# A change to a kernel

A Trainium2 kernel in Tile. Each change is traced through the code before it is run; then its result is given, and at the end why.

## The inputs

From the reference program:

~~~python
D_MODEL = 1024
BATCH = 1
SEQ = 1024
DEPTH = 2
CHUNK = 64
Q_BLOCK = 128
N_EVEN = (DEPTH + 1) // 2
N_ODD = DEPTH // 2
MLA_HEADS = 8
MLA_Q_LORA = 384
MLA_KV_LORA = 256
MLA_NOPE = 64
MLA_ROPE = 32
MLA_V = 64
SB_HEADS = 8
SB_HEAD_DIM = 64
SB_W = SB_HEADS * SB_HEAD_DIM
AB_WIDTH = MLA_HEADS * MLA_V + SB_W
AB_IN = MLA_Q_LORA + MLA_KV_LORA + MLA_ROPE + 3 * SB_W + AB_WIDTH
DIFF_HEADS = 8
DIFF_HEAD_DIM = 64
DIFF_QK = DIFF_HEADS * 2 * DIFF_HEAD_DIM
DIFF_WIDTH = DIFF_HEADS * 2 * DIFF_HEAD_DIM
DIFF_IN = 2 * DIFF_QK + 2 * DIFF_WIDTH
REL_BUCKETS = 32
REL_MAX_DIST = 128
ROPE_THETA = 10000.0
NORM_EPS = 1e-6
SUBLN_EPS = 1e-5
NEG_INF = -1e30
kernel_name = 'hybrid_mla_stickbreak_diffattn_encoder'
_drawn_inputs = setup_inputs
def setup_inputs(seed: int = 0) -> dict:
    key = jax.random.key(seed)
    ks = jax.random.split(key, 24)
    nrm = lambda k, shape, s: jax.random.normal(k, shape, jnp.float32) * s
    D = D_MODEL
    return {
        'x': nrm(ks[0], (BATCH, SEQ, D), 1.0),
        'c': nrm(ks[1], (BATCH, D), 1.0),
        'pos_offset': (jax.random.randint(ks[2], (BATCH,), 0, 64) * CHUNK).astype(jnp.int32),
        'rel_bias_table': nrm(ks[3], (REL_BUCKETS, DIFF_HEADS), 0.5),
        'ada_w': nrm(ks[4], (DEPTH, D, 3 * D), D ** -0.5),
        'ada_b': nrm(ks[5], (DEPTH, 3 * D), 0.01),
        'norm_g': 1.0 + nrm(ks[6], (DEPTH, D), 0.01),
        'final_g': 1.0 + nrm(ks[7], (D,), 0.01),
        'ab_w_in': nrm(ks[8], (N_EVEN, D, AB_IN), D ** -0.5),
        'ab_q_norm_g': 1.0 + nrm(ks[9], (N_EVEN, MLA_Q_LORA), 0.01),
        'ab_kv_norm_g': 1.0 + nrm(ks[10], (N_EVEN, MLA_KV_LORA), 0.01),
        'ab_w_uq': nrm(ks[11], (N_EVEN, MLA_Q_LORA, MLA_HEADS * (MLA_NOPE + MLA_ROPE)), MLA_Q_LORA ** -0.5),
        'ab_w_ukv': nrm(ks[12], (N_EVEN, MLA_KV_LORA, MLA_HEADS * (MLA_NOPE + MLA_V)), MLA_KV_LORA ** -0.5),
        'ab_w_out': nrm(ks[13], (N_EVEN, AB_WIDTH, D), AB_WIDTH ** -0.5),
        'dif_w_in': nrm(ks[14], (N_ODD, D, DIFF_IN), D ** -0.5),
        'dif_lam_q1': nrm(ks[15], (N_ODD, DIFF_HEAD_DIM), 0.1),
        'dif_lam_k1': nrm(ks[16], (N_ODD, DIFF_HEAD_DIM), 0.1),
        'dif_lam_q2': nrm(ks[17], (N_ODD, DIFF_HEAD_DIM), 0.1),
        'dif_lam_k2': nrm(ks[18], (N_ODD, DIFF_HEAD_DIM), 0.1),
        'dif_subln_g': 1.0 + nrm(ks[19], (N_ODD, 2 * DIFF_HEAD_DIM), 0.01),
        'dif_w_out': nrm(ks[20], (N_ODD, DIFF_WIDTH, D), DIFF_WIDTH ** -0.5),
    }
def setup_inputs(seed=0):
    import zlib
    import numpy as np
    out = dict(_drawn_inputs(seed))
    spreads = {}
    factors = {'ada_b': 4.59,
     'norm_g': 8.0,
     'final_g': 34.347,
     'ab_q_norm_g': 8.0,
     'ab_kv_norm_g': 8.0,
     'dif_lam_q1': 4.693,
     'dif_lam_k1': 6.304,
     'dif_lam_q2': 4.985,
     'dif_lam_k2': 8.0,
     'dif_subln_g': 64.0,
     'rel_bias_table': 3.043}
    for name, (base, spread) in spreads.items():
        noise = np.random.default_rng([zlib.crc32(name.encode()), seed]).standard_normal(out[name].shape)
        drawn = base * np.exp(spread * noise) if base else spread * noise
        out[name] = __import__('jax').numpy.asarray(drawn.astype(out[name].dtype))
    for name, factor in factors.items():
        out[name] = (out[name] * factor).astype(out[name].dtype)
    return out
~~~

## The kernel

This version passes the check below. Parts that the changes do not touch are left out, as marked.

~~~python
import math
from contextlib import ExitStack
import numpy as np
import concourse.bass as bass
import concourse.tile as tile
from concourse import mybir
from concourse.masks import make_identity
from concourse._compat import with_exitstack
F32 = mybir.dt.float32
F32R = mybir.dt.float32r
BF16 = mybir.dt.bfloat16
I32 = mybir.dt.int32
AF = mybir.ActivationFunctionType
ALU = mybir.AluOpType
AX = mybir.AxisListType
PSUM = bass.MemoryType.PSUM
DRAM = bass.MemoryType.DRAM
P = 128
D = 1024
S = 1024
KC = D // P
NT = S // P
NB_AB = 22
NEG = -1e30
ORDER = (4, 0, 5, 1, 6, 2, 7, 3)
LAM_INIT = 0.8 - 0.6 * math.exp(-0.3)
NREL = 1152
NZB = 4
VB0 = 2
EH = "pool"
EL = "pool"
N_FILL = (3, 3, 3, 3, 2, 2, 4, 4)
QB1 = 3
N_AHEAD = ((0, "vs", 1), (1, "zt", 2), (4, "w_st", 2), (5, "w_st", 2))
SC = "avavavvv"
LOK = lambda k, g: k in (0, 7)
WLO = ("vec", "pool")
PT1 = 3
ZB1 = 2
INV_FREQ = (
# ... lines 41 to 45 left out
BUCKET_STARTS = (
# ... lines 47 to 51 left out
def _two_pi_parts():
    rest = 2.0 * math.pi
    parts = []
    for _ in range(3):
        m, e = math.frexp(rest)
        part = math.ldexp(math.floor(m * 1024.0) / 1024.0, e)
        parts.append(part)
        rest -= part
    parts.append(rest)
    return parts
@with_exitstack
def kernel_body(ctx, tc, a, out):
    nc = tc.nc
    mm = nc.tensor.matmul
    def dma(dst, src):
        dst = dst.bitcast(F32) if dst.dtype == F32R else dst
        src = src.bitcast(F32) if src.dtype == F32R else src
        return nc.sync.dma_start(dst, src)
    const = ctx.enter_context(tc.tile_pool(name="const", bufs=1))
    wpool = ctx.enter_context(tc.tile_pool(name="wpool", bufs=2))
    rpool = ctx.enter_context(tc.tile_pool(name="rpool", bufs=16))
    dram = ctx.enter_context(tc.tile_pool(name="dram", bufs=1, space=DRAM))
    ps_s = ctx.enter_context(tc.tile_pool(name="ps_s", bufs=3, space=PSUM))
    ps_t = ctx.enter_context(tc.tile_pool(name="ps_t", bufs=2, space=PSUM))
    ps_v = ctx.enter_context(tc.tile_pool(name="ps_v", bufs=1, space=PSUM))
    ps_d = ctx.enter_context(tc.tile_pool(name="ps_d", bufs=2, space=PSUM))
    def res(name, dt=F32R):
        return rpool.tile([P, S], dt, name=name, tag="res")
    def s_bank():
        return ps_s.tile([P, 512], F32, name="sc", tag="sc")
    def t_bank():
        return ps_t.tile([P, 512], F32, name="tr", tag="tr")
    def v_bank():
        return ps_v.tile([P, 512], F32, name="pv", tag="pv")
    def d_bank():
        return ps_d.tile([P, 512], F32, name="psd", tag="psd")
    zs_d = dram.tile([4, P, S], F32, name="zs_d")
    yh_d = [dram.tile([8, P, S], F32, name=f"yh{i}_d") for i in range(2)]
    yl_d = [dram.tile([8, P, S], F32, name=f"yl{i}_d") for i in range(2)]
    cqh_d = dram.tile([3, P, S], F32, name="cqh_d")
    cql_d = dram.tile([3, P, S], F32, name="cql_d")
    ckh_d = dram.tile([2, P, S], F32, name="ckh_d")
    ckl_d = dram.tile([2, P, S], F32, name="ckl_d")
    tq_d = dram.tile([2, P, S], F32, name="tq_d")
    rq_d = dram.tile([NT, P], F32, name="rq_d")
    rkv_d = dram.tile([NT, P], F32, name="rkv_d")
    krot_d = dram.tile([P, S], F32, name="krot_d")
    xp_d = dram.tile([S, D], F32, name="xp_d")
    x1_d = dram.tile([S, D], F32, name="x1_d")
    rel_r = dram.tile([8, NREL], F32, name="rel_r")
    rel_d = dram.tile([8, 24, NREL], F32, name="rel_d")
    rin_d = dram.tile([8, NT, P], F32, name="rin_d")
    rst_d = dram.tile([8, NT, P], F32, name="rst_d")
    gate_d = dram.tile([2, D], F32, name="gate_d")
    smalls = const.tile([P, 82], F32, name="smalls")
# ... lines 107 to 109 left out
    identf = const.tile([P, P], F32, name="identf")
    make_identity(nc, identf)
    identb = const.tile([P, P], BF16, name="identb")
    make_identity(nc, identb)
    ones_sq = const.tile([P, P], F32, name="ones_sq")
    nc.gpsimd.memset(ones_sq, 1.0)
    ones = ones_sq[:, 0:1]
    mask_sb = const.tile([P, P], BF16, name="mask_sb")
# ... lines 118 to 120 left out
    mask_ch = const.tile([P, P], BF16, name="mask_ch")
    nc.gpsimd.memset(mask_ch, 0.0)
    nc.gpsimd.memset(mask_ch[0:64, 64:128], NEG)
    modc = [const.tile([P, 16], F32, name=f"modc{i}") for i in range(2)]
    gsc = [const.tile([P, 8], F32, name=f"gsc{i}") for i in range(2)]
    c_act = const.tile([P, 8], F32, name="c_act")
    neglam = const.tile([P, 1], F32, name="neglam")
    subgl = const.tile([P, 1], F32, name="subgl")
    def sub(eng, out_, x_, y_):
        return (nc.vector if eng == "vec" else nc.gpsimd).tensor_tensor(out_, x_, y_, op=ALU.subtract)
    def split(hi, lo, src, eng_hi="act", eng_lo="vec"):
        if eng_hi == "act":
            nc.scalar.copy(hi, src)
        else:
            (nc.vector if eng_hi == "vec" else nc.gpsimd).tensor_copy(hi, src)
        return sub(eng_lo, lo, src, hi.bitcast(F32))
    def wprep(src, n=1024, eng_hi="act", eng_lo="pool", alloc=None):
        st = wpool.tile([P, 1024], F32, name="w_st", tag="w_st")
        dma(st[:, :n], src)
        alloc = alloc or (lambda name: wpool.tile([P, 1024], F32R, name=name, tag=name))
        hi, lo = alloc("w_hi"), alloc("w_lo")
        split(hi[:, :n], lo[:, :n], st[:, :n], eng_hi, eng_lo)
        return hi[:, :n], lo[:, :n]
    def mm3(ps, sh, sl, mh, ml, start, stop):
        mm(ps, sh, mh, start=start, stop=False)
        mm(ps, sh, ml, start=False, stop=False)
        mm(ps, sl, mh, start=False, stop=stop)
    def dense_fm(w, rhs, evac, bank=None):
        wh, wl = (t.rearrange("p (k c) -> p k c", c=P) for t in w)
        nk = len(rhs)
        for half in range(2):
            ps = (bank or d_bank)()
            sl = slice(half * 512, half * 512 + 512)
            for k in range(nk):
                mm3(ps, wh[:, k, :], wl[:, k, :], rhs[k][0][:, sl], rhs[k][1][:, sl], k == 0, k == nk - 1)
            evac(ps, half, sl)
    def rstd_cols(pool, ss, n, scale, eps, name, extra=None):
        h, r, t = (pool.tile([P, n], F32, name=name + x, tag=name + x, bufs=2) for x in "hrt")
        if extra is None:
            nc.vector.tensor_scalar(h, ss, scale, eps, op0=ALU.mult, op1=ALU.add)
        else:
            nc.vector.scalar_tensor_tensor(t, extra, eps, extra, op0=ALU.mult, op1=ALU.mult)
            nc.vector.scalar_tensor_tensor(h, ss, scale, t, op0=ALU.mult, op1=ALU.add)
        ri = r.bitcast(I32)
        nc.vector.tensor_scalar(ri, h.bitcast(I32), 1, None, op0=ALU.logical_shift_right)
        nc.vector.tensor_scalar(ri, ri, -1, 0x5F3759DF, op0=ALU.mult, op1=ALU.add)
        nc.vector.tensor_scalar(h, h, -0.5, None, op0=ALU.mult)
        for _ in range(3):
            nc.vector.tensor_mul(t, r, r)
            nc.vector.tensor_mul(t, t, h)
            nc.vector.scalar_tensor_tensor(r, t, 1.5, r, op0=ALU.add, op1=ALU.mult)
        return r
    def row_out(pool, cols, n, dst, bank):
        tr = bank()
        nc.tensor.transpose(tr[0:n, 0:P], cols, identf)
        row = pool.tile([16, P], F32, name="row", tag="row", bufs=2)
        nc.vector.tensor_copy(row[0:n], tr[0:n, 0:P])
        dma(dst, row[0:n])
    def row_bc(src, n):
        o = src.rearrange("(o t) p -> o (t p)", o=1)
        if src.shape[0] == NT:
            return o.to_broadcast([n, S])
        return o.rearrange("o (b x) -> o b x", b=2).to_broadcast([n, 2, 256])
    def cols_bc(dg, cols, bank):
        ps = bank()
        for n in range(4):
            sl = slice(n * P, n * P + P)
            nc.vector.tensor_scalar(dg[:, sl], identf, cols[:, n:n + 1], None, op0=ALU.mult)
            mm(ps[:, sl], ones_sq, dg[:, sl], start=True, stop=True)
        return ps
    def row_sums(tile_of, nt, bank):
        ps = bank()
        for t in range(nt):
            mm(ps[:, t:t + 1], tile_of(t), ones, start=True, stop=True)
        return ps[:, 0:nt]
    def modulate(pool, hT, layer, k, sl, src, eng_hi, eng_lo):
        hf = pool.tile([P, 512], F32, name="hf", tag="hf", bufs=3)
        nc.scalar.activation(hf, src, AF.Identity, scale=gsc[layer][:, k:k + 1], bias=modc[layer][:, k:k + 1])
        return split(hT[k][0][:, sl], hT[k][1][:, sl], hf, eng_hi, eng_lo)
    def mod_finish(layer):
        nc.vector.tensor_scalar(gsc[layer], modc[layer][:, 8:16], 1.0, None, op0=ALU.add)
        nc.vector.tensor_mul(gsc[layer], gsc[layer], ng[:, layer * 8:layer * 8 + 8])
    def z_evac(z, func, scale):
        def evac(ps, half, sl):
            nc.scalar.activation(z[:, sl], ps, func, scale=scale)
            if func == AF.Sigmoid:
                nc.vector.tensor_mul(z[:, sl], z[:, sl], ps)
            else:
                nc.vector.scalar_tensor_tensor(z[:, sl], z[:, sl], 1.0, ps, op0=ALU.add, op1=ALU.mult)
        return evac
    def v_evac(vs, scale=None):
        def evac(ps, half, sl):
            if scale is None:
                nc.scalar.copy(vs[:, sl], ps)
            else:
                nc.vector.tensor_mul(vs[:, sl], ps, scale[:, sl])
        return evac
    def v_rows(vs, hi, lo, n):
        for g in range(2):
            tr = t_bank()
            for j in range(4):
                nc.tensor.transpose(tr[:, j * P:(j + 1) * P], vs[:, (4 * g + j) * P:(4 * g + j + 1) * P], identf)
            src = tr.rearrange("p (t e d) -> p t e d", t=4, e=n)
            nc.scalar.copy(hi(g), src)
            sub("vec", lo(g), src, hi(g).bitcast(F32))
    def v_pair(vs, vt):
        v_rows(vs, lambda g: vt[:, 4 * g:4 * g + 4, 0::3, :], lambda g: vt[:, 4 * g:4 * g + 4, 1:3, :], 2)
    def pieces(i):
        L = P * (i + 1)
        if i < 4:
            return [(0, L, max(256, L))]
        return [(0, 512, 512), (512, L - 512, max(256, L - 512))]
    def scores(i, pairs, mask):
        q = slice(i * P, i * P + P)
        got = []
        for lo_, n, nn in pieces(i):
            ps = s_bank()
            diag = mask is not None and lo_ <= i * P < lo_ + n
            for m, (st, mv) in enumerate(pairs):
                mm(ps[:, :nn], st[:, q], mv[:, lo_:lo_ + nn], start=m == 0, stop=not diag and m == len(pairs) - 1)
            if diag:
                mm(ps[:, i * P - lo_:i * P - lo_ + P], identb, mask, start=False, stop=True)
            got.append((ps[:, :n], slice(lo_, lo_ + n)))
        return got
    def transpose_chunk(c, pa, pb):
        tiles = []
        for j in range(c + 1):
            tr = t_bank()
            lo_ = 0 if j < c else P
            if j < c:
                nc.tensor.transpose(tr[:, 0:P], pa[:, (2 * j + 1) * P:(2 * j + 2) * P], identf)
            nc.tensor.transpose(tr[:, P:256], pb[:, (2 * j + 1) * P:(2 * j + 2) * P], identf)
            nc.tensor.transpose(tr[:, 256:384], pa[:, 2 * j * P:(2 * j + 1) * P], identf)
            nc.tensor.transpose(tr[:, 384:512], pb[:, 2 * j * P:(2 * j + 1) * P], identf)
            th = pools["pt"].tile([P, 512], F32R, name="pt_h", tag="pt_h")
            tl = pools["pt"].tile([P, 512], F32R, name="pt_l", tag="pt_l")
            if j == c:
                nc.gpsimd.memset(th[:, 0:P].bitcast(F32), 0.0)
                nc.gpsimd.memset(tl[:, 0:P].bitcast(F32), 0.0)
            split(th[:, lo_:], tl[:, lo_:], tr[:, lo_:], "act", "vec")
            tiles.append((th, tl))
        return tiles
    def pv_chunk(dst, tiles, passes):
        n = len(tiles)
        for j, tt in enumerate(tiles):
            for m in range(2):
                kb = 2 * j + 1 - m
                ps_ = passes(kb)
                for x, (st, w) in enumerate(ps_):
                    mm(dst, st, tt[w][:, m * 256:m * 256 + 256],
                       start=j == 0 and m == 0 and x == 0,
                       stop=j == n - 1 and m == 1 and x == len(ps_) - 1)
    def run_heads(weights_fn, passes, done, mid=None):
        pt = {}
        pv = None
        for idx, i in enumerate(ORDER):
            pt[i] = weights_fn(i)
            if mid is not None and idx in (3, 7):
                mid(idx // 4)
            if idx in (2, 3, 6, 7):
                c = i // 2
                b = 0 if c < 2 else 1
                if idx in (2, 6):
                    pv = v_bank()
                tiles = transpose_chunk(c, pt[2 * c], pt[2 * c + 1])
                pv_chunk(pv[:, b * 256:b * 256 + 256], tiles, passes)
                if idx in (3, 7):
                    done(pv, 0 if idx == 3 else 1)
    def w_tile(i):
        if i < 4:
            return pools["pw"].tile([P, 512], F32, name="f0", tag="f0", bufs=2)
        return pools["pw"].tile([P, 1024], F32, name="g0", tag="g0", bufs=3)
    def u_tile(i):
        if i < 4:
            return pools["pu"].tile([P, 514], F32, name="f1", tag="f1", bufs=2)
        return pools["pu"].tile([P, 1026], F32, name="g1", tag="g1", bufs=2)
    def qk_dense(w, hT, b_t, bank=None):
        a_t = pools["qk"].tile([P, S], F32R, name="qk_a", tag="qk_a")
        k_t = pools["qk"].tile([P, S], F32R, name="qk_k", tag="qk_k")
        def evac(ps, half, sl):
            split(a_t[:, sl], k_t[:, sl], ps, "act", "vec")
        dense_fm(w, hT, evac, bank)
        dma(b_t[0:64], k_t[0:64])
        dma(k_t[0:64], a_t[64:128])
        dma(a_t[64:128], a_t[0:64])
        return a_t, b_t, k_t
    def zero_lo(n, pool):
        ts = [pool.tile([P, S], F32R, name=f"qk_b{j}", tag=f"qk_b{j}", bufs=1) for j in range(n)]
        for t_ in ts:
            nc.gpsimd.memset(t_[64:128].bitcast(F32), 0.0)
        return ts
    def half_passes(vt, e):
        st = lambda kb: vt[:, kb, 2 * e:2 * e + 2, :].rearrange("p s d -> p (s d)")
        return lambda kb: [(st(kb), 0), (st(kb), 1)]
    def par_view(ap, par):
        return ap.rearrange("p (b c x) -> p c b x", b=2, c=2)[:, par]
    def halves(ap):
        return ap.rearrange("p (b x) -> p b x", b=2)
    def col(i):
        return (i // 2) % 2 * 4 + i // 4 * 2 + i % 2
    def put_y(layer, blk, par, y, keep, pool, tag_h, tag_l, bufs):
        if keep is not None:
            split(halves(keep[par][0]), halves(keep[par][1]), y, "act", "vec")
            return
        yh = pool.tile([P, 512], F32R, name="yh", tag=tag_h, bufs=bufs)
        yl = pool.tile([P, 512], F32R, name="yl", tag=tag_l, bufs=bufs)
        split(halves(yh), halves(yl), y, "act", "pool")
        dma(par_view(yh_d[layer][blk], par), halves(yh))
        dma(par_view(yl_d[layer][blk], par), halves(yl))
    def keep_y():
        return [(pools["qk"].tile([P, S], F32R, name="y_h", tag="qk_a")[:, :512],
                 pools["qk"].tile([P, S], F32R, name="y_l", tag="qk_k")[:, :512]) for _ in range(2)]
    def finish_half(pool, pv, par, e, ot):
        mine = slice(0, 64) if e == 0 else slice(64, 128)
        other = slice(64, 128) if e == 0 else slice(0, 64)
        cp = pool.tile([P, 512], F32, name="cp", tag="cp", bufs=1)
        nc.scalar.copy(cp[mine], pv[other])
        nc.vector.tensor_tensor(par_view(ot, par)[mine], halves(pv)[mine], halves(cp)[mine], op=ALU.add)
    def load_wo(layer, half, f2s, alloc, gate, eng):
        wo = {}
        for f2 in f2s:
            st = wpool.tile([P, 1024], F32, name="w_st", tag="w_st")
            dma(st, a[f"wo{layer}"][half, f2])
            st2 = st.rearrange("p (x c) -> p x c", x=2)
            for x in range(2):
                eng.tensor_tensor(st2[:, x], st2[:, x], gate, op=ALU.mult)
            hi = alloc(f"wo{layer}{half}h{f2}")
            lo = alloc(f"wo{layer}{half}l{f2}")
            split(hi, lo, st, "act", "pool")
            for x in range(2):
                wo[2 * f2 + x] = (hi[:, x * 512:x * 512 + 512], lo[:, x * 512:x * 512 + 512])
        return wo
    def load_y(layer, t, f0, n, pool=None):
        yt = []
        for src, nm in ((yh_d[layer], "hi"), (yl_d[layer], "lo")):
            if pool is None:
                y_ = wpool.tile([P, 1024], F32R, name="w_" + nm, tag="w_" + nm)
            else:
                y_ = pool.tile([P, 4 * P], F32R, name="y_" + nm, tag="y_" + nm, bufs=2)
            y_ = y_.rearrange("p (f c) -> p f c", c=P)[:, :n, :]
            dma(y_, src[f0:f0 + n, :, t * P:t * P + P].rearrange("f p c -> p f c"))
            yt.append(y_)
        return {f0 + j: (yt[0][:, j, :], yt[1][:, j, :]) for j in range(n)}
    def rows_of(y2, t, f):
        o = col(t) % 4 * P
        return {f: tuple(y_[:, o:o + P] for y_ in y2[col(t) // 4])}
    def cycle_bank():
        cyc[0] += 1
        return (s_bank, s_bank, s_bank, d_bank, d_bank)[cyc[0] % 5]()
    def out_half(ys, wo, fs, x_, xr, bank):
        ps = bank()
        for n, f in enumerate(fs):
            mm3(ps, ys[f][0], ys[f][1], wo[f][0], wo[f][1], n == 0, n == len(fs) - 1)
        nc.vector.tensor_tensor(x_, ps, xr, op=ALU.add)
    def load_gate(pool, layer, half):
        g = pool.tile([P, 512], F32, name="gate", tag="gate", bufs=1)
        dma(g, gate_d[layer:layer + 1, half * 512:half * 512 + 512].to_broadcast([P, 512]))
        return g
    def ada_sweep(pool, src, acc):
        for kk in range(KC):
            st = pool.tile([P, 2048], F32, name="ada_st", tag="ld", bufs=NLD)
            src(st, slice(kk * P, (kk + 1) * P))
            for q in range(4):
                s_, a_ = (t[:, q * 512:q * 512 + 512] for t in (st, acc))
                if kk == 0:
                    nc.vector.tensor_scalar(a_, s_, c_act[:, 0:1], None, op0=ALU.mult)
                else:
                    nc.vector.scalar_tensor_tensor(a_, s_, c_act[:, kk:kk + 1], a_, op0=ALU.mult, op1=ALU.add)
            yield kk
    def ada_cols(dst, bias, acc):
        ps = t_bank()
        for n in range(16):
            mm(ps[:, n:n + 1], acc[:, n * P:n * P + P], ones, start=True, stop=True)
        nc.vector.tensor_tensor(dst.rearrange("p (i n) -> p i n", n=8), ps[:, 0:16].rearrange("p (i n) -> p i n", n=8), bias, op=ALU.add)
    pools = {}
    cyc = [0]
    NLD = 6
    X_TAGS = [("lsq0", 1), ("lsq1", 1), ("lsq2", 1), ("zb", 2), ("zb", 2), ("lat_h", 2), ("lat_h", 2), ("lat_l", 2)]
    hT = [(res(f"h0h{k}"), res(f"h0l{k}")) for k in range(KC)]
    with tc.tile_pool(name="a0", bufs=1, reuse_waits="tile") as a0:
        sgc = a0.tile([P, 8], F32, name="sgc")
# ... lines 402 to 404 left out
        def ada_load(k):
            ada_st[k] = a0.tile([P, KC, 256], F32, name="ada_st", tag="ld", bufs=NLD)
            dma(ada_st[k].rearrange("p r c -> p (r c)"), a["ada_k"][k])
            return ada_st[k]
        xts = []
        junka = a0.tile([P, 2, D], F32, name="junka", tag="acc")
        for g in range(2):
            ss = a0.tile([P, 4], F32, name="ss", tag="ss", bufs=2)
            for j in range(4):
                t = 4 * g + j
                tag, bufs = X_TAGS[t]
                xt = a0.tile([P, D], F32, name="xt", tag=tag, bufs=bufs)
                dma(xt, a["x"][t * P:t * P + P, :])
                if j % 2:
                    junk = a0.tile([P, D], F32, name="junk", tag="junk")
# ... lines 420 to 433 left out
        def ada_block(k):
            st = ada_st[k] if k in ada_st else ada_load(k)
            ac = a0.tile([P, 256], F32, name="ack", tag="ack", bufs=2)
# ... lines 437 to 453 left out
        w3 = a0.tile([P, 2, 1024], F32R, name="w3", tag="acc")
# ... lines 455 to 464 left out
        w4 = a0.tile([P, 2, 1024], F32R, name="w4", tag="ld", bufs=NLD)
        wk = [wprep(a["w0"][19], alloc=lambda name: w4[:, 0 if name == "w_hi" else 1, :])]
        tab = a0.tile([32, 8], F32, name="tab")
        dma(tab, a["tab"])
        rows = a0.tile([8, NREL], F32, name="rows", tag="junk")
        for s3 in range(3):
            cl = slice(s3 * 384, s3 * 384 + 384)
            oh = a0.tile([32, 512], F32, name="oh", tag="hf", bufs=3)
# ... lines 473 to 477 left out
        def ada_rest():
            def src(st, r):
                dma(st[:, 0:1024], a["ada_w"][0, r, 2048:3072])
                dma(st[:, 1024:2048], a["ada_w"][1, r, 2048:3072])
            bias = adab.rearrange("p (i n) -> p i n", n=8)
            for n in range(2):
                acc = a0.tile([P, 2048], F32, name="acc", tag="acc")
                yield from ada_sweep(a0, src if n == 0 else lambda st, r: dma(st, a["ada_w"][1, r, 0:2048]), acc)
                if n == 0:
                    gt = a0.tile([P, 16], F32, name="gt")
# ... lines 488 to 492 left out
        def more(n):
            with tc.issue_after(ready.ins), tc.issue_after(behind.ins):
                for _ in range(n):
                    next(rest, None)
        def latent(nblk, w_first, gain, hi_d, lo_d, row_d, banks=None):
            tags = [("lsq0", 1), ("lsq1", 1), ("lsq2", 1)] if banks else [("zb", 2)] * 2
            sq = [a0.tile([P, S], F32, name="lsq", tag=tag, bufs=bufs) for tag, bufs in tags]
            for b in range(nblk):
                lh = a0.tile([P, S], F32R, name="lat_h", tag="lat_h", bufs=2)
                ll = a0.tile([P, S], F32R, name="lat_l", tag="lat_l", bufs=2)
                def evac(ps, half, sl):
                    nc.scalar.activation(sq[b][:, sl], ps, AF.Square)
                    nc.scalar.activation(lh[:, sl], ps, AF.Copy, scale=gain[:, b:b + 1])
                    nc.vector.scalar_tensor_tensor(ll[:, sl], ps, gain[:, b:b + 1], lh[:, sl].bitcast(F32),
                                                   op0=ALU.mult, op1=ALU.subtract)
# ... lines 508 to 520 left out
        krt = a0.tile([P, S], F32, name="krt", tag="lat_h", bufs=2)
        def kr_evac(ps, half, sl):
            nc.vector.tensor_mul(krt[:, sl], ps, cs[:, sl])
        behind = latent(3, 16, qg, cqh_d, cql_d, rq_d, first)
        with tc.issue_after(ready.ins):
            pos_i = a0.tile([P, 1], I32, name="pos_i")
            dma(pos_i, a["pos"].to_broadcast([P, 1]))
            pos_f = a0.tile([P, 1], F32, name="pos_f")
            nc.vector.tensor_copy(pos_f, pos_i)
            ar = a0.tile([P, S], F32, name="ar", tag="ld", bufs=NLD)
            dma(ar, a["arange"].to_broadcast([P, S]))
            cs = a0.tile([P, S], F32, name="cs", tag="cs")
            nred = a0.tile([P, S], F32, name="nred", tag="junk")
# ... lines 534 to 542 left out
            lamt = a0.tile([P, 4, 64], F32, name="lamt", tag="ld", bufs=NLD)
            dma(lamt.rearrange("p n d -> p (n d)"), a["lam"].to_broadcast([P, 256]))
            lj = a0.tile([P, 2, 64], F32, name="lj")
            nc.vector.tensor_mul(lj, lamt[:, 0::2, :], lamt[:, 1::2, :])
            le = a0.tile([P, 2], F32, name="le")
# ... lines 548 to 552 left out
        rqb = a0.tile([P, S], F32, name="rqb", tag="lsq2", bufs=1)
# ... lines 554 to 556 left out
        te = a0.tile([P, S], F32, name="te", tag="lsq0")
# ... lines 558 to 560 left out
        to = a0.tile([P, S], F32, name="to", tag="lsq1")
# ... lines 562 to 566 left out
        krc = a0.tile([P, S], F32, name="krc", tag="lat_l", bufs=2)
# ... lines 568 to 575 left out
        for b in range(NZB):
            z = a0.tile([P, S], F32, name="zb", tag="zb", bufs=2)
# ... lines 578 to 583 left out
    enter = lambda st, name, bufs, side="left": st.enter_context(
        tc.tile_pool(name=name, bufs=bufs, side=side, reuse_waits="tile"))
# ... lines 586 to 590 left out
    yp = enter(atb, "yp0", 2)
    mp = enter(atb, "mp", 1)
# ... lines 593 to 595 left out
    def v_tiles():
        vs = yp.tile([P, S], F32, name="vs", tag="vs", bufs=1)
        vt = yp.tile([P, NT, 4, 64], F32R, name="vt", tag="vt", bufs=VB0)
        return vs, vt
    qb = zero_lo(2, zp)
    for pr in range(4):
        ot = yp.tile([P, S], F32, name="ot", tag="ot", bufs=1)
        vs, vt = v_tiles()
# ... lines 604 to 606 left out
        zt = zp.tile([P, S], F32, name="zt", tag="zt")
        for e in range(2):
            a_t, b_t, k_t = qk[e]
            def sb_weights(i):
                L = P * (i + 1)
                u, w = u_tile(i), w_tile(i)
                nc.gpsimd.memset(u[:, L:L + 1], 1.0)
                for ps, sl in scores(i, [(a_t, k_t), (b_t, k_t)], mask_sb):
                    nc.scalar.activation(u[:, sl], ps, AF.Sigmoid, scale=-0.125)
                    nc.scalar.activation(w[:, sl], ps, AF.Sigmoid, scale=0.125)
                ur = u[:, 0:L][:, ::-1]
                nc.vector.tensor_tensor_scan(ur, ur, ur, 1.0, op0=ALU.mult, op1=ALU.bypass)
                nc.vector.tensor_mul(w[:, :L], w[:, :L], u[:, 1:L + 1])
                return w
            run_heads(sb_weights, half_passes(vt, e), lambda pv, par: finish_half(yp, pv, par, e, ot))
            if e == 0:
                qk.append(qk_dense(wprep(a["w0"][2 * pr + 1]), hT, qb[1]))
                dense_fm(wprep(a["w0"][8 + pr]), hT, z_evac(zt, AF.Sigmoid, 1.0))
        if pr < 4 - NZB:
            zm = zp.tile([P, S], F32, name="zt", tag="zt")
            dense_fm(wprep(a["w0"][12 + NZB + pr]), hT, z_evac(zm, AF.Sigmoid, 1.0))
            dma(zs_d[NZB + pr], zm)
        nc.gpsimd.tensor_mul(ot, ot, zt)
        for par in range(2):
            put_y(0, 4 + pr, par, par_view(ot, par), None, yp, "yh", "yl", 1)
    sbp.close()
    mla = ExitStack()
# ... lines 634 to 641 left out
    rkv = mp.tile([P, S], F32, name="rkv")
    dma(rkv, row_bc(rkv_d, P))
    for b in range(3):
        cq.append((res(f"cqh{b}"), res(f"cql{b}")))
# ... lines 646 to 650 left out
    kst = [(res(f"ksh{e}"), res(f"ksl{e}")) for e in range(2)]
    rr = (slice(64, 128), slice(0, 64))
    nr = (slice(0, 64), slice(64, 128))
    for half in range(2):
        sl = slice(half * 512, half * 512 + 512)
        kr_t = mp.tile([P, 512], F32, name="kr_t", tag="mq_f", bufs=2)
        dma(kr_t, krot_d[:, sl])
        for e in range(2):
            split(kst[e][0][rr[e], sl], kst[e][1][rr[e], sl], kr_t[rr[e]], "act", "pool")
    wo_alloc = lambda n: wop.tile([P, S], F32R, name=n, tag="wo")
    def rows_part(half, wo, fs, src):
        sl = slice(half * 512, half * 512 + 512)
        for t in range(NT):
            ys = load_y(0, t, fs[0], len(fs), mf)
            xr = mf.tile([P, 512], F32, name="xr", tag="xr", bufs=1)
            dma(xr, src[t * P:t * P + P, sl])
            out_half(ys, wo, fs, xr, xr, d_bank)
            dma(xp_d[t * P:t * P + P, sl], xr)
            yield
    def fill():
        for half in range(2):
            yield from rows_part(half, load_wo(0, half, (2, 3), wo_alloc, load_gate(mf, 0, half), nc.gpsimd), (4, 5, 6, 7), a["x"])
        yield from rows_part(0, wo_a, (0, 1, 2), xp_d)
    filler = fill()
    y_last = None
    def mla_prep(h):
        pr, e = divmod(h, 2)
        qh_ = qkp.tile([P, S], F32R, name="mq_h", tag="qk_a")
        ql_ = qkp.tile([P, S], F32R, name="mq_l", tag="qk_k")
        def q_evac(ps, half, sl):
            qt = mp.tile([P, 512], F32, name="mq_f", tag="mq_f", bufs=2)
            nc.vector.tensor_mul(qt, ps, tq[e][:, sl])
            split(qh_[:, sl], ql_[:, sl], qt, "act", "pool")
        def kn_evac(ps, half, sl):
            knp = mp.tile([P, 512], F32, name="kn_f", tag="mq_f", bufs=2)
            nc.vector.tensor_mul(knp, ps, rkv[:, sl])
            for e_ in range(2):
                split(kst[e_][0][nr[e_], sl], kst[e_][1][nr[e_], sl], knp[nr[e_]], "act", "pool")
        if e == 0:
            pair["wq"] = wprep(a["wuq"][pr], 768, EH, EL)
        dense_fm([w[:, e * 384:e * 384 + 384] for w in pair["wq"]], cq, q_evac)
        if e == 0:
            pair["ot"] = yp.tile([P, S], F32, name="ot", tag="ot", bufs=1)
            vs, pair["vt"] = v_tiles()
            wkv = wprep(a["wukv"][pr], 512, EH, EL)
            dense_fm([w[:, 0:256] for w in wkv], ck, v_evac(vs, rkv))
            dense_fm([w[:, 256:512] for w in wkv], ck, kn_evac)
            v_pair(vs, pair["vt"])
            pair["zt"] = mf.tile([P, S], F32, name="zt", tag="zt", bufs=1)
            dma(pair["zt"], zs_d[pr])
        return qh_, ql_
    pair = {}
    prep = mla_prep(0)
    for h in range(8):
        pr, e = divmod(h, 2)
        qh_, ql_ = prep
        vt, ot, zt = pair["vt"], pair["ot"], pair["zt"]
        if h == 6:
            wo_a = load_wo(0, 0, (0, 1), res, load_gate(mf, 0, 0), nc.gpsimd)
        if h == 7:
            y_last = keep_y()
        kh_, kl_ = kst[e]
        lst = mp.tile([P, NT], F32, name="lst", tag="lst", bufs=2)
        lst2 = mp.tile([P, 4], F32, name="lst2", tag="lst2", bufs=2)
        def mla_weights(i):
            w = w_tile(i)
            st = mp.tile([P, 3], F32, name="st", tag="st", bufs=4)
            got = scores(i, [(qh_, kh_), (qh_, kl_), (ql_, kh_)], mask_ch)
            for n, (ps, sl) in enumerate(got):
                nc.vector.reduce_max(st[:, n:n + 1], ps, axis=AX.X)
            if i < 4:
                nc.vector.tensor_scalar(st[:, 2:3], st[:, 0:1], -mscale, None, op0=ALU.mult)
            else:
                nc.vector.tensor_scalar(st[:, 2:3], st[:, 0:1], st[:, 1:2], -mscale, op0=ALU.max, op1=ALU.mult)
            c1, c2 = col(i), col(i) // 4 * 2 + i % 2
            for n, (ps, sl) in enumerate(got):
                nc.scalar.activation(w[:, sl], ps, AF.Exp, scale=mscale, bias=st[:, 2:3],
                                     accum_out=lst[:, c1:c1 + 1] if n == 0 else lst2[:, c2:c2 + 1])
            return w
        def mla_mid(par):
            c1 = slice(4 * par, 4 * par + 4)
            rl = mp.tile([P, 4], F32, name="rl", tag="rl", bufs=2)
            nc.vector.tensor_tensor(lst[:, 4 * par + 2:4 * par + 4], lst[:, 4 * par + 2:4 * par + 4],
                                    lst2[:, 2 * par:2 * par + 2], op=ALU.add)
            nc.vector.reciprocal(rl, lst[:, c1])
            row_out(mp, rl, 4, rin_d[h, c1], t_bank)
            rb = mp.tile([P, 512], F32, name="rb", tag="rb", bufs=1)
            dma(halves(rb)[nr[e]], row_bc(rin_d[h, c1], 64))
            z_ = par_view(zt, par)
            nc.gpsimd.tensor_tensor(z_[nr[e]], halves(rb)[nr[e]], z_[nr[e]], op=ALU.mult)
        def mla_done(pv, par):
            finish_half(yp, pv, par, e, ot)
            if e == 1:
                z_, o_ = par_view(zt, par), par_view(ot, par)
                nc.vector.tensor_tensor(o_, o_, z_, op=ALU.mult)
                put_y(0, pr, par, o_, y_last, yp, "yh", "yl", 1)
        run_heads(mla_weights, half_passes(vt, e), mla_done, mla_mid)
        if h < 7:
            prep = mla_prep(h + 1)
        for _ in range(N_FILL[h]):
            next(filler)
    next(filler, None)
    wo_b = load_wo(0, 1, (0, 1), wo_alloc, load_gate(mf, 0, 1), nc.gpsimd)
    hT = [(res(f"h1h{k}"), res(f"h1l{k}")) for k in range(KC)]
    mla.close()
    atb.close()
    with tc.tile_pool(name="c0", bufs=1, reuse_waits="tile") as c0:
        xr_of = lambda: c0.tile([P, D], F32, name="xr", tag="xr", bufs=2)
        junk = c0.tile([P, D], F32, name="junk")
        xr2 = [xr_of() for _ in range(2)]
        xs = {t: c0.tile([P, D], F32, name=f"x1_{t}") for t in (0, 1, 4, 5, 2, 3, 6, 7)}
        ssq = [c0.tile([P, 4], F32, name=f"ss{g}") for g in range(2)]
        for t in (0, 1, 4, 5, 2, 3, 6, 7):
            ys = load_y(0, t, 0, 3)
            ys.update(rows_of(y_last, t, 3))
            if t < 2:
                xr = wpool.tile([P, 1024], F32, name="w_st", tag="w_st")
            elif t in (4, 5):
                xr = xr2[t - 4]
            else:
                xr = xr_of()
            dma(xr, xp_d[t * P:t * P + P, :])
            for wo, fs, sl in ((wo_b, (0, 1, 2, 3), slice(512, 1024)), (wo_a, (3,), slice(0, 512))):
                out_half(ys, wo, fs, xs[t][:, sl], xr[:, sl], cycle_bank)
            dma(x1_d[t * P:t * P + P, :], xs[t])
            nc.scalar.activation(junk, xs[t], AF.Square, accum_out=ssq[t // 4][:, t % 4:t % 4 + 1])
            if t not in (3, 7):
                continue
            g = t // 4
            rs = rstd_cols(c0, ssq[g], 4, 1.0 / D, 1e-6, "rd")
            for j in range(4):
                nc.vector.tensor_scalar(xs[4 * g + j], xs[4 * g + j], rs[:, j:j + 1], None, op0=ALU.mult)
            for k in range(KC):
                tr = t_bank()
                for j in range(4):
                    nc.tensor.transpose(tr[:, j * P:(j + 1) * P], xs[4 * g + j][:, k * P:(k + 1) * P], identf)
                modulate(c0, hT, 1, k, slice(g * 512, g * 512 + 512), tr, "vec", "pool" if k % 2 else "vec")
# ... lines 788 to 794 left out
    pools["pt"] = enter(db, "pt1", PT1)
    yp = enter(db, "yp1", 1)
    qb = zero_lo(QB1, qkp)
    nq = 0
    for h in range(8):
        bank = s_bank if h == 0 else d_bank
        comps = []
        for c in range(2):
            comps.append(qk_dense(wprep(a["w1"][2 * h + c]), hT, qb[nq % QB1], bank))
            nq += 1
            if c == 0:
                vs = yp.tile([P, S], F32, name="vs", tag="vs")
                dense_fm(wprep(a["wv1"][h]), hT, v_evac(vs), bank)
                zt = yp.tile([P, S], F32, name="zt", tag="zt", bufs=ZB1)
                dense_fm(wprep(a["w1"][16 + h]), hT, z_evac(zt, AF.Tanh, 0.5), bank)
        v_t = yp.tile([P, NT, 2, 128], F32R, name="v_t", tag="v_t")
        v_rows(vs, lambda g: v_t[:, 4 * g:4 * g + 4, 0:1, :], lambda g: v_t[:, 4 * g:4 * g + 4, 1:2, :], 1)
        tz = yp.tile([P, S], F32, name="tz", tag="tz")
        rel = rel_d[h]
        dma(tz, bass.AP(tensor=rel.tensor, offset=rel.offset + 127, ap=[[NREL - 16, 8], [NREL - 1, 16], [1, S]]))
        nc.gpsimd.memset(tz[0:64, 960:1024], NEG)
        lst = yp.tile([P, NT], F32, name="lst", tag="lst", bufs=2)
        lst2 = yp.tile([P, 4], F32, name="lst2", tag="lst2", bufs=2)
        fin = []
        def diff_weights(i):
            L = P * (i + 1)
            st = yp.tile([P, 10], F32, name="st", tag="st", bufs=4)
# ... lines 822 to 840 left out
        rb = yp.tile([P, S], F32, name="rb", tag="rb")
# ... lines 842 to 859 left out
        def diff_done(pv, par):
            ov = yp.tile([P, 512], F32, name="ov", tag="ov", bufs=2)
            nc.scalar.copy(ov, pv)
            sq = yp.tile([P, 512], F32, name="sq", tag="sq", bufs=2)
            nc.scalar.activation(sq, ov, AF.Square)
            z_ = par_view(zt, par)
            nc.vector.scalar_tensor_tensor(z_, halves(ov), subgl, z_, op0=ALU.mult, op1=ALU.mult)
            fin.append(sq)
            if par == 1 and h < 7:
                diff_finish((0, 1))
# ... lines 870 to 872 left out
    wo = [load_wo(1, half, range(4), res, load_gate(yp, 1, half), nc.vector) for half in range(2)]
    order = (0, 1, 4, 5, 2, 3, 6, 7)
    ahead = {}
    for t, tag, bufs in N_AHEAD:
        ys = load_y(1, t, 0, 6)
        xa = ahead[t] = (wpool if tag == "w_st" else yp).tile([P, D], F32, name="xa", tag=tag, bufs=bufs)
# ... lines 879 to 883 left out
    with tc.tile_pool(name="e0", bufs=1, reuse_waits="tile") as e0:
        fg = e0.tile([P, D], F32, name="fg")
        dma(fg, a["final_g"].to_broadcast([P, D]))
        for t in order:
# ... lines 888 to 892 left out
            else:
                xr = wpool.tile([P, 1024], F32, name="w_st", tag="w_st")
                dma(xr, x1_d[t * P:t * P + P, :])
            xn = e0.tile([P, D], F32, name="xn", tag="xn", bufs=3)
# ... lines 897 to 899 left out
            junk = e0.tile([P, D], F32, name="junk", tag="junk", bufs=1)
            ss = e0.tile([P, 1], F32, name="ss", tag="ss", bufs=2)
# ... lines 902 to 908 left out
    def blk(w):
        k = w.shape[0] // P
        return w.reshape(k, P, w.shape[1]).transpose(1, 0, 2).reshape(P, -1)
    def wo_blk(w):
        return w.reshape(4, 2, P, 2, 512).transpose(3, 0, 2, 1, 4).reshape(2, 4, P, 1024)
    def cols(v):
        return v.reshape(-1, P).T
    w = f["ab_w_in"][0]
    cq, ckv, kr, qs, ks, vs, z = np.split(w, [384, 640, 672, 1184, 1696, 2208], axis=1)
# ... lines 918 to 944 left out
    for (s, b), (e, _) in zip(starts[:-1], starts[1:]):
# ... lines 946 to 966 left out
def kernel(**inputs):
# ... lines 968 to 972 left out
    for name, arr in arrays.items():
        aps[name] = nc.dram_tensor(f"in_{name}_dram", arr.shape, mybir.dt.from_np(arr.dtype), kind="ExternalInput").ap()
    out = nc.dram_tensor("out_0_dram", (S, D), F32, kind="ExternalOutput").ap()
# ... lines 976 to 980 left out
~~~

## The check

Each version is built for the chip and then run in the instruction-level simulator with its race detector on. The run must end, and the outputs must be finite and agree with the reference within bounds. A version can fail by a data race, a semaphore race, a deadlock, NaN or inf, wrong values, a read of memory that it has not written, or a refusal by the build. The simulator fills memory that was never written with NaN and refuses most reads of bytes that still belong to an earlier tile. Tile gives a tile its slot at its first write; tiles of one tag take their slots in the order in which the code first writes them, while other ready work may be reordered; a deadlock over slots is found when the kernel is built.

## Change 1, to the kernel above

~~~diff
--- before.py
+++ after.py
@@ -23,6 +23,7 @@
 NB_AB = 22
 NEG = -1e30
 ORDER = (4, 0, 5, 1, 6, 2, 7, 3)
+ORDER_SEQ = (0, 1, 4, 2, 3, 5, 6, 7)
 LAM_INIT = 0.8 - 0.6 * math.exp(-0.3)
 NREL = 1152
 NZB = 4
@@ -154,8 +155,8 @@
             for k in range(nk):
                 mm3(ps, wh[:, k, :], wl[:, k, :], rhs[k][0][:, sl], rhs[k][1][:, sl], k == 0, k == nk - 1)
             evac(ps, half, sl)
-    def rstd_cols(pool, ss, n, scale, eps, name, extra=None):
-        h, r, t = (pool.tile([P, n], F32, name=name + x, tag=name + x, bufs=2) for x in "hrt")
+    def rstd_cols(pool, ss, n, scale, eps, name, extra=None, bufs=2):
+        h, r, t = (pool.tile([P, n], F32, name=name + x, tag=name + x, bufs=bufs) for x in "hrt")
         if extra is None:
             nc.vector.tensor_scalar(h, ss, scale, eps, op0=ALU.mult, op1=ALU.add)
         else:
@@ -193,8 +194,8 @@
         for t in range(nt):
             mm(ps[:, t:t + 1], tile_of(t), ones, start=True, stop=True)
         return ps[:, 0:nt]
-    def modulate(pool, hT, layer, k, sl, src, eng_hi, eng_lo):
-        hf = pool.tile([P, 512], F32, name="hf", tag="hf", bufs=3)
+    def modulate(pool, hT, layer, k, sl, src, eng_hi, eng_lo, tag="hf", bufs=3):
+        hf = pool.tile([P, 512], F32, name="hf", tag=tag, bufs=bufs)
         nc.scalar.activation(hf, src, AF.Identity, scale=gsc[layer][:, k:k + 1], bias=modc[layer][:, k:k + 1])
         return split(hT[k][0][:, sl], hT[k][1][:, sl], hf, eng_hi, eng_lo)
     def mod_finish(layer):
@@ -270,22 +271,24 @@
                     mm(dst, st, tt[w][:, m * 256:m * 256 + 256],
                        start=j == 0 and m == 0 and x == 0,
                        stop=j == n - 1 and m == 1 and x == len(ps_) - 1)
-    def run_heads(weights_fn, passes, done, mid=None):
+    def run_heads(weights_fn, passes, done, mid=None, seq=False):
         pt = {}
         pv = None
-        for idx, i in enumerate(ORDER):
+        order, mids, turns = (ORDER_SEQ, (4, 7), (2, 5, 6, 7)) if seq else (ORDER, (3, 7), (2, 3, 6, 7))
+        for idx, i in enumerate(order):
             pt[i] = weights_fn(i)
-            if mid is not None and idx in (3, 7):
-                mid(idx // 4)
-            if idx in (2, 3, 6, 7):
-                c = i // 2
-                b = 0 if c < 2 else 1
-                if idx in (2, 6):
+            if mid is not None and idx in mids:
+                mid(mids.index(idx))
+            if idx in turns:
+                n = turns.index(idx)
+                c = n if seq else i // 2
+                b = c % 2 if seq else c // 2
+                if n % 2 == 0:
                     pv = v_bank()
                 tiles = transpose_chunk(c, pt[2 * c], pt[2 * c + 1])
                 pv_chunk(pv[:, b * 256:b * 256 + 256], tiles, passes)
-                if idx in (3, 7):
-                    done(pv, 0 if idx == 3 else 1)
+                if n % 2 == 1:
+                    done(pv, n // 2)
     def w_tile(i):
         if i < 4:
             return pools["pw"].tile([P, 512], F32, name="f0", tag="f0", bufs=2)
@@ -312,12 +315,14 @@
     def half_passes(vt, e):
         st = lambda kb: vt[:, kb, 2 * e:2 * e + 2, :].rearrange("p s d -> p (s d)")
         return lambda kb: [(st(kb), 0), (st(kb), 1)]
-    def par_view(ap, par):
+    def par_view(ap, par, seq=False):
+        if seq:
+            return halves(ap[:, 512 * par:512 * par + 512])
         return ap.rearrange("p (b c x) -> p c b x", b=2, c=2)[:, par]
     def halves(ap):
         return ap.rearrange("p (b x) -> p b x", b=2)
-    def col(i):
-        return (i // 2) % 2 * 4 + i // 4 * 2 + i % 2
+    def col(i, seq=False):
+        return i if seq else (i // 2) % 2 * 4 + i // 4 * 2 + i % 2
     def put_y(layer, blk, par, y, keep, pool, tag_h, tag_l, bufs):
         if keep is not None:
             split(halves(keep[par][0]), halves(keep[par][1]), y, "act", "vec")
@@ -330,12 +335,12 @@
     def keep_y():
         return [(pools["qk"].tile([P, S], F32R, name="y_h", tag="qk_a")[:, :512],
                  pools["qk"].tile([P, S], F32R, name="y_l", tag="qk_k")[:, :512]) for _ in range(2)]
-    def finish_half(pool, pv, par, e, ot):
+    def finish_half(pool, pv, par, e, ot, seq=False):
         mine = slice(0, 64) if e == 0 else slice(64, 128)
         other = slice(64, 128) if e == 0 else slice(0, 64)
         cp = pool.tile([P, 512], F32, name="cp", tag="cp", bufs=1)
         nc.scalar.copy(cp[mine], pv[other])
-        nc.vector.tensor_tensor(par_view(ot, par)[mine], halves(pv)[mine], halves(cp)[mine], op=ALU.add)
+        nc.vector.tensor_tensor(par_view(ot, par, seq)[mine], halves(pv)[mine], halves(cp)[mine], op=ALU.add)
     def load_wo(layer, half, f2s, alloc, gate, eng):
         wo = {}
         for f2 in f2s:
@@ -361,9 +366,9 @@
             dma(y_, src[f0:f0 + n, :, t * P:t * P + P].rearrange("f p c -> p f c"))
             yt.append(y_)
         return {f0 + j: (yt[0][:, j, :], yt[1][:, j, :]) for j in range(n)}
-    def rows_of(y2, t, f):
-        o = col(t) % 4 * P
-        return {f: tuple(y_[:, o:o + P] for y_ in y2[col(t) // 4])}
+    def rows_of(y2, t, f, seq=False):
+        o = col(t, seq) % 4 * P
+        return {f: tuple(y_[:, o:o + P] for y_ in y2[col(t, seq) // 4])}
     def cycle_bank():
         cyc[0] += 1
         return (s_bank, s_bank, s_bank, d_bank, d_bank)[cyc[0] % 5]()
@@ -639,7 +644,7 @@
         ck.append((res(f"ckh{b}"), res(f"ckl{b}")))
         dma(ck[b][0], ckh_d[b])
         dma(ck[b][1], ckl_d[b])
-    rkv = mp.tile([P, S], F32, name="rkv")
+    rkv = mp.tile([P, S], F32, name="rkv", tag="rkv")
     dma(rkv, row_bc(rkv_d, P))
     for b in range(3):
         cq.append((res(f"cqh{b}"), res(f"cql{b}")))
@@ -710,6 +715,7 @@
         if h == 7:
             y_last = keep_y()
         kh_, kl_ = kst[e]
+        seq = h == 7
         lst = mp.tile([P, NT], F32, name="lst", tag="lst", bufs=2)
         lst2 = mp.tile([P, 4], F32, name="lst2", tag="lst2", bufs=2)
         def mla_weights(i):
@@ -722,7 +728,8 @@
                 nc.vector.tensor_scalar(st[:, 2:3], st[:, 0:1], -mscale, None, op0=ALU.mult)
             else:
                 nc.vector.tensor_scalar(st[:, 2:3], st[:, 0:1], st[:, 1:2], -mscale, op0=ALU.max, op1=ALU.mult)
-            c1, c2 = col(i), col(i) // 4 * 2 + i % 2
+            c1 = col(i, seq)
+            c2 = i - 4 if seq else c1 // 4 * 2 + i % 2
             for n, (ps, sl) in enumerate(got):
                 nc.scalar.activation(w[:, sl], ps, AF.Exp, scale=mscale, bias=st[:, 2:3],
                                      accum_out=lst[:, c1:c1 + 1] if n == 0 else lst2[:, c2:c2 + 1])
@@ -730,21 +737,24 @@
         def mla_mid(par):
             c1 = slice(4 * par, 4 * par + 4)
             rl = mp.tile([P, 4], F32, name="rl", tag="rl", bufs=2)
-            nc.vector.tensor_tensor(lst[:, 4 * par + 2:4 * par + 4], lst[:, 4 * par + 2:4 * par + 4],
-                                    lst2[:, 2 * par:2 * par + 2], op=ALU.add)
+            if not seq:
+                nc.vector.tensor_tensor(lst[:, 4 * par + 2:4 * par + 4], lst[:, 4 * par + 2:4 * par + 4],
+                                        lst2[:, 2 * par:2 * par + 2], op=ALU.add)
+            elif par == 1:
+                nc.vector.tensor_tensor(lst[:, 4:8], lst[:, 4:8], lst2, op=ALU.add)
             nc.vector.reciprocal(rl, lst[:, c1])
             row_out(mp, rl, 4, rin_d[h, c1], t_bank)
             rb = mp.tile([P, 512], F32, name="rb", tag="rb", bufs=1)
             dma(halves(rb)[nr[e]], row_bc(rin_d[h, c1], 64))
-            z_ = par_view(zt, par)
+            z_ = par_view(zt, par, seq)
             nc.gpsimd.tensor_tensor(z_[nr[e]], halves(rb)[nr[e]], z_[nr[e]], op=ALU.mult)
         def mla_done(pv, par):
-            finish_half(yp, pv, par, e, ot)
+            finish_half(yp, pv, par, e, ot, seq)
             if e == 1:
-                z_, o_ = par_view(zt, par), par_view(ot, par)
+                z_, o_ = par_view(zt, par, seq), par_view(ot, par, seq)
                 nc.vector.tensor_tensor(o_, o_, z_, op=ALU.mult)
                 put_y(0, pr, par, o_, y_last, yp, "yh", "yl", 1)
-        run_heads(mla_weights, half_passes(vt, e), mla_done, mla_mid)
+        run_heads(mla_weights, half_passes(vt, e), mla_done, mla_mid, seq)
         if h < 7:
             prep = mla_prep(h + 1)
         for _ in range(N_FILL[h]):
@@ -752,39 +762,46 @@
     next(filler, None)
     wo_b = load_wo(0, 1, (0, 1), wo_alloc, load_gate(mf, 0, 1), nc.gpsimd)
     hT = [(res(f"h1h{k}"), res(f"h1l{k}")) for k in range(KC)]
+    xs = {}
+    ssq = [mp.tile([P, 4], F32, name=f"ss{g}") for g in range(2)]
+    def e_row(t, junk, bank):
+        ys = load_y(0, t, 0, 3)
+        ys.update(rows_of(y_last, t, 3, True))
+        dma(xs[t], xp_d[t * P:t * P + P, :])
+        for wo, fs, sl in ((wo_b, (0, 1, 2, 3), slice(512, 1024)), (wo_a, (3,), slice(0, 512))):
+            out_half(ys, wo, fs, xs[t][:, sl], xs[t][:, sl], bank)
+        dma(x1_d[t * P:t * P + P, :], xs[t])
+        nc.scalar.activation(junk, xs[t], AF.Square, accum_out=ssq[t // 4][:, t % 4:t % 4 + 1])
+    def e_norm(g, pool):
+        rs = rstd_cols(pool, ssq[g], 4, 1.0 / D, 1e-6, "rd", bufs=1)
+        for j in range(4):
+            nc.vector.tensor_scalar(xs[4 * g + j], xs[4 * g + j], rs[:, j:j + 1], None, op0=ALU.mult)
+    def e_mod(g, ks, bank, *hf):
+        for k in ks:
+            tr = bank()
+            for j in range(4):
+                nc.tensor.transpose(tr[:, j * P:(j + 1) * P], xs[4 * g + j][:, k * P:(k + 1) * P], identf)
+            modulate(hf[0], hT, 1, k, slice(g * 512, g * 512 + 512), tr, "vec", "pool" if k % 2 else "vec", *hf[1:])
+    xs[0] = yp.tile([P, D], F32, name="x1_0", tag="vs", bufs=1)
+    xv = yp.tile([P, 2, D], F32, name="x1_v", tag="vt", bufs=VB0)
+    xs[1], xs[2] = xv[:, 0, :], xv[:, 1, :]
+    xs[3] = mp.tile([P, D], F32, name="x1_3", tag="rkv")
+    junk = wpool.tile([P, 1024], F32, name="junk", tag="w_st")
+    for t in range(4):
+        e_row(t, junk, d_bank)
+    e_norm(0, mp)
+    e_mod(0, range(6), d_bank, mp, "mq_f", 2)
     mla.close()
     atb.close()
     with tc.tile_pool(name="c0", bufs=1, reuse_waits="tile") as c0:
-        xr_of = lambda: c0.tile([P, D], F32, name="xr", tag="xr", bufs=2)
         junk = c0.tile([P, D], F32, name="junk")
-        xr2 = [xr_of() for _ in range(2)]
-        xs = {t: c0.tile([P, D], F32, name=f"x1_{t}") for t in (0, 1, 4, 5, 2, 3, 6, 7)}
-        ssq = [c0.tile([P, 4], F32, name=f"ss{g}") for g in range(2)]
-        for t in (0, 1, 4, 5, 2, 3, 6, 7):
-            ys = load_y(0, t, 0, 3)
-            ys.update(rows_of(y_last, t, 3))
-            if t < 2:
-                xr = wpool.tile([P, 1024], F32, name="w_st", tag="w_st")
-            elif t in (4, 5):
-                xr = xr2[t - 4]
-            else:
-                xr = xr_of()
-            dma(xr, xp_d[t * P:t * P + P, :])
-            for wo, fs, sl in ((wo_b, (0, 1, 2, 3), slice(512, 1024)), (wo_a, (3,), slice(0, 512))):
-                out_half(ys, wo, fs, xs[t][:, sl], xr[:, sl], cycle_bank)
-            dma(x1_d[t * P:t * P + P, :], xs[t])
-            nc.scalar.activation(junk, xs[t], AF.Square, accum_out=ssq[t // 4][:, t % 4:t % 4 + 1])
-            if t not in (3, 7):
-                continue
-            g = t // 4
-            rs = rstd_cols(c0, ssq[g], 4, 1.0 / D, 1e-6, "rd")
-            for j in range(4):
-                nc.vector.tensor_scalar(xs[4 * g + j], xs[4 * g + j], rs[:, j:j + 1], None, op0=ALU.mult)
-            for k in range(KC):
-                tr = t_bank()
-                for j in range(4):
-                    nc.tensor.transpose(tr[:, j * P:(j + 1) * P], xs[4 * g + j][:, k * P:(k + 1) * P], identf)
-                modulate(c0, hT, 1, k, slice(g * 512, g * 512 + 512), tr, "vec", "pool" if k % 2 else "vec")
+        for t in range(4, 8):
+            xs[t] = c0.tile([P, D], F32, name=f"x1_{t}")
+        for t in range(4, 8):
+            e_row(t, junk, cycle_bank)
+        e_norm(1, c0)
+        e_mod(0, (6, 7), t_bank, c0)
+        e_mod(1, range(KC), t_bank, c0)
     at0.close()
     at1 = ExitStack()
     pools["qk"] = enter(at1, "qk1", QB1, "right")
~~~

### Trace

1. Hunks in order.
 - `ORDER_SEQ` is added.
 - `rstd_cols` takes `bufs`; `modulate` takes `tag` and `bufs`.
 - `run_heads` takes `seq`, with new `mids` and `turns`.
 - `par_view`, `col`, `finish_half` and `rows_of` take `seq`.
 - Head 7 of the MLA loop sets `seq = h == 7`, which alters the columns of `lst`, `lst2`, `rin_d`, `zt` and `ot`.
 - The c0 block is split. Rows 0..3 run before `mla.close()` in `yp` slots "vs" and "vt", `mp` slot "rkv" and `wpool` slot "w_st". Rows 4..7 run in `c0`. `ssq` moves to `mp`.

2. Head 7's schedule: are all tiles of a chunk written before it reads them? Order 0,1,4,2,3,5,6,7 with turns at idx 2,5,6,7 gives chunks 0,1,2,3.
 - Idx 2: chunk 0 reads `pt[0]`, `pt[1]`, made at idx 0 and 1.
 - Idx 5: chunk 1 reads `pt[2]`, `pt[3]` from idx 3 and 4.
 - Idx 6: chunk 2 reads 4 and 5, from idx 2 and 5.
 - Idx 7: chunk 3 reads 6 and 7.

3. Do the weight slots suffice? Tag f0 has 2: blocks 0 and 1, then 2 and 3, whose first writes follow chunk 0 in code order. Tag g0 has 3: blocks 4, 5, 6. Block 7 needs block 4's slot, and chunk 2, the reader of block 4, is written at idx 6, before `weights_fn(7)`. No later reader holds either slot.

4. Is the pv bank right? `n % 2 == 0` takes a bank at chunks 0 and 2; `b = c % 2` puts chunks 0,1 and 2,3 in columns 0:256 and 256:512. `done(pv, n // 2)` runs at n = 1 and 3. Chunk 1's `start` clears bits of the whole bank, which the Trainium skill's PSUM page says leaves the data alone, and chunk 0's group has stopped. Tile keeps the single bank until `done` has read it.

5. Softmax sums. For `seq`, `c1 = i` and `c2 = i - 4`; the second piece exists only for i of 4 to 7, so `lst2` columns 0..3 are all written by idx 7. `mid(0)` at idx 4 reads `lst[:, 0:4]`, blocks 0,1,2,3, all written by then, with one piece each and no addition. `mid(1)` at idx 7 adds all of `lst2` to `lst[:, 4:8]`. Column 4, written at idx 2, is untouched by `mid(0)`. `rin_d[7, 0:4]` then holds tokens 0..511 in order, matching `halves(ap[:, 512 * par:...])`.

6. Does mixing views between head 6 and head 7 scramble anything? Both views only select natural columns of `ot` and `zt`. Head 6 fills all of partitions 0:64; head 7 fills 64:128 per contiguous half. `mla_done(0)` multiplies columns 0..511, scaled by `mid(0)` at idx 4 before the turn at idx 5. `keep[0]` then holds tokens 0..511, and `rows_of(..., True)` takes offset `t % 4 * 128` of `y2[t // 4]`: t = 0 gives 0 of half 0, t = 5 gives 128 of half 1, t = 7 gives 384 of half 1.

7. New homes of rows 0..3. "vs" is 4 KiB, as is `xs[0]`. "vt" is 8*4*64*4 = 8 KiB, as is `[P, 2, D]`. "rkv" is 4 KiB. Who still reads the old tiles? `vs` of pair 3 was read by `v_pair`; "vt" has two slots and the older belongs to pair 2; `rkv` was last read in `mla_prep(6)`. All are released before row 0. `dma(xs[t], xp_d...)` is the first write, and the filler's 24 yields equal the sum of `N_FILL` (3+3+3+3+2+2+4+4), with `next(filler, None)` after it, so both halves of `xp_d` are written.

8. In-place `out_half(..., xs[t][:, sl], xs[t][:, sl], bank)`: the add has one PSUM input and one SBUF input equal to its output, element by element. Legal on VectorE. Only the final halves are added: f 0..3 for columns 512:1024, f 3 for 0:512, as in the removed block.

9. Resident slots. `hT` of layer 1 wants 16 of the 16 "res" slots. `wo_a` was made by `res`, and its f2 = 1 pair (hi and lo) is read until `e_row(7)`. Does `e_mod(0, range(6))` block? It first writes 12 tiles; 16 - 2 = 14 are free once `cq`, `tq`, `kst` and the f2 = 0 pair of `wo_a` are done, after head 7. Does row 7 wait on k = 7? Rows 4..7 use `cycle_bank`, that is s and d banks, and `x1_t`; k = 7 holds one `t_bank` and one `hf` of three. In code order rows 4..7 come first anyway. No cycle.

10. Scratch. `modulate` with "mq_f", 2 buffers, `[P, 512]` matches that tag. "rd" tiles with `bufs=1` are used once per pool. GpSimd reads only `hf` and `hi`, both SBUF. The first `junk` in "w_st" is released after row 3, before the next `wprep`.

11. Tiles across `atb.close()`. `xs[0..3]` (`yp`, `mp`) are read by `e_mod(0, (6, 7), t_bank, c0)` and `ssq[1]` (`mp`) is first written by `e_row(4)`, both after the close. Does `c0` reuse their bytes too soon? Pools carry `reuse_waits="tile"`, and a release depends on all accessors, so a `c0` tile on top of `xs[0]` waits for those transposes.
 - Can that wait cycle? The k = 6 and 7 transposes write two `t_bank` slots and need no `c0` tile, so they finish and free `xs[0..3]`, even with `x1_4` or `hf` on top.
 - `ssq[1]` is harder: if `junk` or `x1_4..7` lay on it, row 4 would wait on itself.

12. Where does `ssq[1]` lie? `c0` holds 4 + 16 + 6 = 26 KiB plus small tiles, from the base left by `atb`. `yp` alone holds vs 4, vt 16, ot 4, cp 2, yh 2, yl 2 = 30 KiB, and is entered before `mp`. With both on the left, `mp` starts above the end of `c0`, so no overlap and no cycle. The entries before `yp`, in left-out lines, can only push `mp` further on. Whether the builder objects to a first write to a tile of a pool already left is not shown.

13. Weighing. The reordering, the sums, the views and the slots all close. The riskiest new access is `accum_out=ssq[t // 4]` for t = 4 in a closed pool, closed by release depending on all accessors and by the 30 KiB of `yp` below `mp`. A pass is the forecast; the residual risk is a build refusal or slot deadlock there.

Verdict before the run: it passes the check (chance of passing: 64 in 100).

### Result

The version passed the check.

## Why change 1 passed

A near version deadlocked:

~~~text
DeadlockException: Deadlock detected!
Tile f0_7562 (needed by I-7571, InstActivation from kernel.py::732) is waiting for a slot of tag 'f0' (without tag= or offset=, a tile's tag is its name) of pool 'pw0' (bufs=2); all of that tag's slots are held by f0_7542, f0_7552.
Tile sc_7646 (needed by I-7647, InstMatmult from kernel.py::241) is waiting for a slot of tag 'sc' (without tag= or offset=, a tile's tag is its name) of pool 'ps_s' (bufs=3); all of that tag's slots are held by sc_7564, sc_7589, sc_7642.
[cut]
~~~

From that version to this one (the hunks that bear on the fault; 3 others are left out):

~~~diff
--- before.py
+++ after.py
@@ -24,5 +24,5 @@
 NEG = -1e30
 ORDER = (4, 0, 5, 1, 6, 2, 7, 3)
-ORDER_SEQ = (0, 2, 1, 3, 4, 6, 5, 7)
+ORDER_SEQ = (0, 1, 4, 2, 3, 5, 6, 7)
 LAM_INIT = 0.8 - 0.6 * math.exp(-0.3)
 NREL = 1152
@@ -275,17 +275,19 @@
         pt = {}
         pv = None
-        for idx, i in enumerate(ORDER_SEQ if seq else ORDER):
+        order, mids, turns = (ORDER_SEQ, (4, 7), (2, 5, 6, 7)) if seq else (ORDER, (3, 7), (2, 3, 6, 7))
+        for idx, i in enumerate(order):
             pt[i] = weights_fn(i)
-            if mid is not None and idx in (3, 7):
-                mid(idx // 4)
-            if idx in (2, 3, 6, 7):
-                c = i // 2
+            if mid is not None and idx in mids:
+                mid(mids.index(idx))
+            if idx in turns:
+                n = turns.index(idx)
+                c = n if seq else i // 2
                 b = c % 2 if seq else c // 2
-                if idx in (2, 6):
+                if n % 2 == 0:
                     pv = v_bank()
                 tiles = transpose_chunk(c, pt[2 * c], pt[2 * c + 1])
                 pv_chunk(pv[:, b * 256:b * 256 + 256], tiles, passes)
-                if idx in (3, 7):
-                    done(pv, 0 if idx == 3 else 1)
+                if n % 2 == 1:
+                    done(pv, n // 2)
     def w_tile(i):
         if i < 4:
~~~

The easiest place to break is head 7's block order against the two "f0" slots: `w_tile` gives every block with `i < 4` a tile of tag "f0", `bufs=2`. A tile is released only after its last read, and head 7's weight tiles are read only in `transpose_chunk(c, pt[2 * c], pt[2 * c + 1])`, a call written after both blocks of the chunk.

With `ORDER_SEQ = (0, 1, 4, 2, 3, 5, 6, 7)` and turns `(2, 5, 6, 7)`, blocks 0 and 1 fill the slots. Chunk 0 is read at idx 2, and blocks 2 and 3 follow at idx 3 and 4. Tag "g0" has 3 slots: blocks 4, 5 and 6 fit, and chunk 2 is read at idx 6, before block 7.

The near version's `(0, 2, 1, 3, 4, 6, 5, 7)` put blocks 0 and 2 in "f0". Block 1 then needed a third slot, while freeing block 0 needed chunk 0, which reads block 1. The message shows this: an `InstActivation` waits for "f0" of `pw0` with both slots held; the holders are likely blocks 0 and 2. The "sc" wait is likely score banks queued behind that blocked Exp; the message is cut. The deciding rule is the slot rule in the check's text, with counts from the code and the message.

On a chip. No chip run of this version is shown, and a pass in the simulator leaves that open.

The trace in hindsight. The forecast was right. Step 3 decided it: "blocks 0 and 1, then 2 and 3, whose first writes follow chunk 0", which is the exact order the near version broke.

Recounted: 24 filler yields against an `N_FILL` sum of 24; 16 - 2 = 14 "res" slots, 12 taken by `range(6)`; 30 KiB in `yp` against 26 KiB in `c0`.

Step 11's freeing rests on other ready work being reordered, which the check's text allows. The pass settles that this build accepts the first write of `ssq[1]` after `mp` is left and finds no slot cycle; the addresses themselves remain unshown.

To carry over. When the order of producing blocks changes in a kernel with few slots per tag, count for each tag the tiles live before the first consumer that frees one. A consumer needing a pair must have both members within the slot count.
